# A change to a kernel

A Trainium2 kernel in raw Bass. Each change is traced through the code before it is run; then its result is given, and at the end why.

## The inputs

From the reference program:

~~~python
D_MODEL = 1024
BATCH = 1
SEQ = 256
DEPTH = 1
FOX_HEADS = 8
FOX_HEAD_DIM = 64
FOX_WIDTH = FOX_HEADS * FOX_HEAD_DIM
RET_HEADS = 4
RET_HEAD_DIM = 128
RET_WIDTH = RET_HEADS * RET_HEAD_DIM
MIX_WIDTH = FOX_WIDTH + RET_WIDTH
D_FF = 4 * D_MODEL
Q_BLOCK = 128
RET_CHUNK = 128
ROPE_BASE = 10000.0
EPS = 1e-6
N_MOD = 6
IN_COLS = 4 * FOX_WIDTH + FOX_HEADS + 4 * RET_WIDTH
DEPTH_2 = 2
NSA_HEADS = 8
NSA_KV_GROUPS = 2
NSA_HPG = NSA_HEADS // NSA_KV_GROUPS
NSA_HEAD_DIM = 64
NSA_WIDTH = NSA_HEADS * NSA_HEAD_DIM
NSA_KV_WIDTH = NSA_KV_GROUPS * NSA_HEAD_DIM
NSA_N_KV = 6
CMP_BLOCK = 32
CMP_STRIDE = 16
SEL_BLOCK = 64
SEL_TOP_N = 16
WINDOW = 512
NSA_QBLOCK = 64
POOL_WINDOWS = (2, 4, 8, 16)
POOL_GROUPS = len(POOL_WINDOWS)
POOL_WIDTH = D_MODEL - NSA_WIDTH
POOL_GROUP_DIM = POOL_WIDTH // POOL_GROUPS
A_IN = NSA_WIDTH + NSA_N_KV * NSA_KV_WIDTH + 3 * NSA_HEADS + POOL_WIDTH
GLA_HEADS = 4
GLA_KEY_WIDTH = D_MODEL // 2
GLA_VAL_WIDTH = D_MODEL
GLA_GATE_RANK = 16
def setup_inputs(seed=0):
    out = dict(first_inputs(seed))
    for name, value in second_inputs(seed + 1).items():
        if name != "x":
            out[name + "_2"] = value
    return out
def setup_inputs(seed=0):
    import zlib
    import numpy as np
    out = dict(_drawn_inputs(seed))
    spreads = {}
    factors = {'q_norm_gain': 8.0,
     'k_norm_gain': 8.0,
     'fox_out_gain': 8.0,
     'ret_out_gain': 7.239,
     'a_cmp_pos_2': 7.672,
     'a_cmp_b1_2': 54.69,
     'c_gate_b_2': 5.543}
    for name, (base, spread) in spreads.items():
        noise = np.random.default_rng([zlib.crc32(name.encode()), seed]).standard_normal(out[name].shape)
        drawn = base * np.exp(spread * noise) if base else spread * noise
        out[name] = __import__('jax').numpy.asarray(drawn.astype(out[name].dtype))
    for name, factor in factors.items():
        out[name] = (out[name] * factor).astype(out[name].dtype)
    return out
~~~

## The kernel

This version passes the check below. Parts that the changes do not touch are left out, as marked.

~~~python
from contextlib import ExitStack
import concourse.bass as bass
from concourse import mybir
F32 = mybir.dt.float32
F32R = mybir.dt.float32r
BF16 = mybir.dt.bfloat16
ACT = mybir.ActivationFunctionType
ALU = mybir.AluOpType
AX = mybir.AxisListType.X
P = 128
D = 1024
S = 256
NT = S // P
KC = D // P
# ... lines 15 to 20 left out
RAW = 6
SPL = 6
LEAD = 3
BLK = 4
KPT = 2
FFB = 256
MLP_STEPS = FF // FFB
MLP_TILES = 4 * MLP_STEPS
# ... lines 29 to 35 left out
T_IN = 0
T_OUT = T_IN + BLK * len(W_IN)
T_MLP0 = T_OUT + 2 * BLK
T_AIN = T_MLP0 + MLP_TILES
# ... lines 40 to 45 left out
FIRST_BLOCKS = 3
FIRST = [(b, q) for q in range(BLK) for b in range(FIRST_BLOCKS)]
ADA_ORDER = [1, 0, 2, 4, 3, 5]
# ... lines 49 to 64 left out
RAW_SEQ = raw_plan()
W_AT = [r for r, (kind, n) in enumerate(RAW_SEQ) if kind == "w"]
ADA_AT = [r for r, (kind, n) in enumerate(RAW_SEQ) if kind == "ada"]
# ... lines 68 to 75 left out
C_ID, C_TRI, C_NEG, C_M01, C_MNG, C_HM = 0, 128, 384, 512, 542, 572
# ... lines 77 to 79 left out
C_SBUF = C_MIX + 512
# ... lines 81 to 83 left out
NCMP = 15
# ... lines 85 to 128 left out
def block_program(nc, dram, out):
    with ExitStack() as ctx:
        def sb(name, shape, dt=F32):
            return ctx.enter_context(nc.sbuf_tensor(name, shape, dt))
        def sem(name):
            return ctx.enter_context(nc.semaphore(name))
# ... lines 135 to 140 left out
        acc = sb("acc", [P, 6 * D])
        rows = sb("rows", [P, 2, D])
        proj = sb("proj", [P, NT, 3072])
        qT = sb("qT", [P, 2 * D])
        kT = sb("kT", [P, 2 * D])
# ... lines 146 to 148 left out
        pr = sb("pr", [P, 2, 512])
        prT = sb("prT", [P, 2, 512])
        cst = sb("cst", [P, C_SBUF])
        tab = sb("tab", [P, 1536])
# ... lines 153 to 157 left out
        cvec = sb("cvec", [P, 4, KC])
# ... lines 159 to 161 left out
        modc = sb("modc", [P, 4 * BLK])
        xT = qT[:, :].rearrange("p (k s) -> p k s", k=KC)
        qkgain = sb("qkgain", [64, 3])
# ... lines 165 to 173 left out
        nsm = sb("nsm", [64, 194])
# ... lines 175 to 179 left out
        AT = ctx.enter_context(nc.psum_tensor("AT", [P, 4, 512], F32))
        ident = cst[:, C_ID:C_ID + P]
        raw_full = [sem(f"raw_full{i}") for i in range(RAW)]
        hi_done = sem("hi_done")
        raw_done = sem("raw_done")
        w_used = sem("w_used")
        half_done = sem("half_done")
        prod_done = sem("prod_done")
        bank_free = [sem("bank_free0"), sem("bank_free1")]
        ld_c, ld_cst, ld_row, ld_tab, ld_sel, ld_sm = [sem(n) for n in (
            "ld_c", "ld_cst", "ld_row", "ld_tab", "ld_sel", "ld_sm")]
        ld_x = [sem("ld_x0"), sem("ld_x1")]
# ... lines 192 to 197 stand in the diff
        var_ready, rstd_ready = sem("var_ready"), sem("rstd_ready")
        sq_done = sem("sq_done")
        sc_free = sem("sc_free")
        src_ready = sem("src_ready")
        tr_done, hThi_done, hTlo_done = sem("tr_done"), sem("hThi_done"), sem("hTlo_done")
        wsm_hi_done, wsm_done = sem("wsm_hi_done"), sem("wsm_done")
        dseq, aseq = sem("dseq"), sem("aseq")
        gt_abs, gt_ln, gt_min, gt_sig = [sem(n) for n in ("gt_abs", "gt_ln", "gt_min", "gt_sig")]
        ffT_mm, ffT_done, ff_mm, ff_abs, ff_ln, ff_done, cum_mm, cum_done = [sem(n) for n in (
            "ffT_mm", "ffT_done", "ff_mm", "ff_abs", "ff_ln", "ff_done", "cum_mm", "cum_done")]
        qk_norm, hd_tr, hd_done = sem("qk_norm"), sem("hd_tr"), sem("hd_done")
        at_mm, at_max, at_exp, at_tr, at_trd, at_pv, at_out = [sem(n) for n in (
            "at_mm", "at_max", "at_exp", "at_tr", "at_trd", "at_pv", "at_out")]
        rope_done, rt_tr, rt_done, rs_mm, rp_done, rv_mm = [sem(n) for n in (
# ... lines 212 to 216 left out
        nt_tr, nt_done, kb_done, c_mm, c_z, c_e, c_gel, c2_mm, c2_done, cs_mm, cs_sub, cs_exp, cs_p = [sem(n) for n in (
            "nt_tr", "nt_done", "kb_done", "c_mm", "c_z", "c_e", "c_gel", "c2_mm", "c2_done", "cs_mm", "cs_sub",
            "cs_exp", "cs_p")]
        ct_tr, ct_done, cv_mm, pm_mm, pm_done, py_mm, pl_hi, pl_lo, at_w, on_hi, on_lo = [sem(n) for n in (
            "ct_tr", "ct_done", "cv_mm", "pm_mm", "pm_done", "py_mm", "pl_hi", "pl_lo", "at_w", "on_hi", "on_lo")]
        ld_mix, ld_nsm, ld_nsa, ld_gla = sem("ld_mix"), sem("ld_nsm"), sem("ld_nsa"), sem("ld_gla")
# ... lines 223 to 228 left out
        def bank(pb, t):
            if pb == 2:
                return AT[:, 2 + t, :]
            return PJ[:, 2 * (1 - pb if pb < 2 else pb % 2) + t, :]
        B_IN, B_OUT = 0, 8
        B_MLP0, B_AIN = 10, 12
# ... lines 235 to 237 left out
        FQ, FK, FV, OG, RV, RG = 0, 512, 1024, 1536, 2048, 2560
        RQ, RK = RG, FK
        VCB, PCT, CSB = 1816, 2328, 2584
# ... lines 241 to 250 stand in the diff
        NSA_O = (3, 0)
# ... lines 252 to 267 left out
        raw_slot = lambda r: raw[:, r % RAW, :]
# ... lines 269 to 358 left out
        def _(pool):
# ... lines 360 to 395 left out
            pool.dma_start(tab[:, :], dram["bands_c"]).then_inc(ld_tab, 16)
# ... lines 397 to 399 left out
                bcast(rows[:, 1, :], dram[b][n // 2]).then_inc(ld_row, 16)
# ... lines 401 to 408 stand in the diff
                           dram["a_cmp_w2_2"][0].rearrange("i e d -> e i d")).then_inc(ld_nsm, 16)
# ... lines 410 to 417 stand in the diff
                rsqrt(S_LN + t, 1)
            pool.wait_ge(pl_lo, 4)
            pool.wait_ge(on_lo, 2)
            bcast(acc[:, GB:GB + 512], dram["c_gate_b_2"][0]).then_inc(ld_gla, 16)
            bcast(acc[:, NG:NG + 256], dram["c_norm_g_2"][0]).then_inc(ld_gla, 16)
# ... lines 423 to 444 left out
        def _(act):
            order = [0]
            def link(ins):
                order[0] += 1
                ins.then_inc(aseq, 1)
                act.wait_ge(aseq, order[0])
            nxt = [0]
            def hi_to(s1):
                while nxt[0] <= s1:
                    s = nxt[0]
                    r = raw_of(s)
                    act.wait_ge(raw_full[r % RAW], raw_full_at(r))
                    if s >= SPL:
                        act.wait_ge(w_used, s - SPL + 1)
                    nc.scalar.activation(whi[:, s % SPL, :], raw_slot(r), ACT.Copy).then_inc(hi_done, 1)
                    nxt[0] += 1
# ... lines 461 to 475 left out
            def mod_row_out(n):
                for j in range(2):
                    act.wait_ge(mod_mm, 2 * n + 2)
                    i = ADA_ORDER[n]
                    nc.scalar.activation(acc[:, i * D + 512 * j:i * D + 512 * (j + 1)],
                                         AT[:, (0, 2, 0, 0, 0, 2)[n] + j, :], ACT.Copy).then_inc(mod_row, 1)
            gates = [0]
            def gate_ln(zs, es):
                for z, e in zip(zs, es):
                    nc.scalar.activation(e, z, ACT.Abs).then_inc(gt_abs, 1)
                gates[0] += NT
                act.wait_ge(gt_abs, gates[0])
                for e in es:
                    ins = nc.scalar.activation(e, e, ACT.Exp, scale=-1.0)
                link(ins)
                for e in es:
                    nc.scalar.activation(e, e, ACT.Ln, bias=1.0).then_inc(gt_ln, 1)
            def gate_sig(k, e):
                act.wait_ge(gt_min, k + 1)
                nc.scalar.activation(e, e, ACT.Exp).then_inc(gt_sig, 1)
# ... lines 496 to 554 left out
            for q in range(4):
                act.wait_ge(xt_tr, q + 1)
                nc.scalar.activation(xT[:, 4 * (q % 2):4 * (q % 2) + 4, rows_of(q // 2)],
# ... lines 558 to 563 stand in the diff
                    how = dict(scale=modc[:, c + 2:c + 3], bias=modc[:, c:c + 1])
                    nc.scalar.activation(hT_hi[:, k, :], xT[:, k, :], ACT.Identity, **how).then_inc(h0_hi, 1)
# ... lines 566 to 576 left out
            act.dma_start(bfor[:, :], dram["b_forget"].broadcast_to([P, 8])).then_inc(ld_sm, 16)
            act.dma_start(qkgain[:, 0:1], dram["q_norm_gain"].rearrange("a d -> d a"),
                          allow_slow_non_contiguous=True).then_inc(ld_sm, 16)
# ... lines 580 to 586 stand in the diff
            nc.scalar.activation(qkgain[:, 2:3], qkgain[:, 0:1], ACT.Copy, scale=0.125).then_inc(cast_done, 1)
            nc.scalar.activation(wsm2[:, :, 0:8], wsm[:, :, 0:8], ACT.Copy).then_inc(wsm_hi_done, 1)
            def ff_turned():
                act.wait_ge(ffT_mm, 1)
                nc.scalar.activation(lfT[:, :], AT[0:16, 0, 0:S], ACT.Copy).then_inc(ffT_done, 1)
# ... lines 592 to 595 left out
            def head_squares(b):
                act.wait_ge(w_used, T_IN + 10 + b)
                for t in range(NT):
                    if b > 0:
                        act.wait_ge(sc_free, 2 * (b - 1) + t + 1)
                    nc.scalar.activation(sc[:, t, :], bank(b, t), ACT.Square).then_inc(sq_done, 1)
            def minus_cum():
                act.wait_ge(cum_mm, 1)
                act.wait_ge(acc_zero, 4)
# ... lines 605 to 628 stand in the diff
            def block_out(pb, s_end, col, n=512, scale=1.0):
                act.wait_ge(w_used, s_end)
                for t in range(NT):
                    nc.scalar.activation(proj[:, t, col:col + n], bank(pb, t)[:, 0:n], ACT.Copy, scale=scale)\
                        .then_inc(bank_free[pb % 2], 1)
            def exps(n):
                br, t, heads = GROUPS[n]
                act.wait_ge(at_max, n + 1)
                if n >= 2:
                    act.wait_ge(at_tr, n - 1)
                w = 512 // len(heads)
                for u, h in enumerate(heads):
                    ins = nc.scalar.activation(pr[:, n % 2, u * w:(u + 1) * w], AT[:, S_BANK[n], u * w:(u + 1) * w],
                                               ACT.Exp, bias=nmax[:, n % 2, u:u + 1],
                                               accum_out=rsum[:, t, 8 * br + h:8 * br + h + 1])
                ins.then_inc(at_exp, 1)
            def fox_squares(t):
                act.wait_ge(at_out, t + 1)
                act.wait_ge(sc_free, 4 + t)
                nc.scalar.activation(sc[:, 0, :], proj[:, t, FQ:FQ + 512], ACT.Square).then_inc(sq_done, 1)
            def turned_out(f):
                t = f % 2
                act.wait_ge(rt_tr, f + 1)
                nc.scalar.activation(rows[:, f // 2, :].rearrange("d (h s) -> d h s", h=4)[:, :, rows_of(t)],
                                     AT[:, f % 2, :].rearrange("d (h s) -> d h s", h=4),
                                     ACT.Copy).then_inc(rt_done, 1)
            def ret_squares(t):
                act.wait_ge(rv_mm, 4)
                act.wait_ge(sc_free, 6)
                for h in range(4):
# ... lines 659 to 679 stand in the diff
                30: [lambda: mod_row_out(3)],
                31: [lambda: gates_ln(7, RG), lambda: gate_sig(2, proj[:, 0, RG:RG + 512]),
# ... lines 682 to 705 left out
            mod_row_out(5)
            hi_to(T_AIN + 1)
# ... lines 708 to 716 stand in the diff
                t, j = (f - 3) // 2, (f - 3) % 2
# ... lines 718 to 724 stand in the diff
                ins.then_inc(c_z, 1)
# ... lines 726 to 752 left out
            def nsa_hi(t):
                act.wait_ge(at_pv, PV_DONE[1][t])
                act.wait_ge(cv_mm, 1)
                act.wait_ge(w_used, T_AOUT)
# ... lines 757 to 764 stand in the diff
                9: [lambda f=f: q_out(f) for f in (5, 6)],
                10: [lambda: exps(6)],
# ... lines 767 to 848 left out
        def _(dve):
            order = [0]
            def link(ins):
                order[0] += 1
                ins.then_inc(dseq, 1)
                dve.wait_ge(dseq, order[0])
            tt, ts, stt = nc.vector.tensor_tensor, nc.vector.tensor_scalar, nc.vector.scalar_tensor_tensor
            heads8 = lambda a: a.rearrange("p (h d) -> p h d", h=8)
            wide = lambda a, d: a.unsqueeze(2).broadcast_to([P, a.shape[1], d])
            nxt, last_ada = [0], [-1]
            def lo_to(s1):
                raw_to(W_AT[s1 + 1] if s1 + 1 < T_END else len(RAW_SEQ))
            def raw_to(end):
                while nxt[0] < end:
                    r = nxt[0]
                    kind, n = RAW_SEQ[r]
                    if kind == "w":
                        dve.wait_ge(hi_done, n + 1)
                        tt(wlo[:, n % SPL, :], raw_slot(r), whi[:, n % SPL, :].bitcast(F32),
# ... lines 868 to 886 stand in the diff
                    nxt[0] += 1
# ... lines 888 to 894 left out
            def quarter_lo(n, q):
                t, j = QUARTERS[n][q]
                dve.wait_ge(hThi_done, units(n) + q + 1)
                hi, lo = split_dst(n, j)
                tt(lo[:, :, rows_of(t)], tr_bank(n, t, j).rearrange("p (c s) -> p c s", c=4),
                   hi[:, :, rows_of(t)].bitcast(F32), ALU.subtract).then_inc(hTlo_done, 1)
# ... lines 901 to 954 left out
            def gate_min(k, z, e):
                dve.wait_ge(gt_ln, k + 1)
                return stt(e, z, 0.0, e, ALU.min, ALU.subtract).then_inc(gt_min, 1)
# ... lines 958 to 994 left out
            link(nc.vector.reciprocal(cvec[:, 2, :], cvec[:, 1, :]))
            link(tt(cvec[:, 3, :], cvec[:, 2, :], cvec[:, 0, :], ALU.mult))
# ... lines 997 to 1007 stand in the diff
                    dve.wait_ge(h0_32, k + 1)
                    tt(hT_lo[:, k, :], pr[:, g % 2, S * (k % 2):S * (k % 2 + 1)], hT_hi[:, k, :].bitcast(F32),
# ... lines 1010 to 1018 stand in the diff
            dve.wait_ge(wsm_hi_done, 1)
            tt(wsm2[:, :, 8:16], wsm[:, :, 0:8], wsm2[:, :, 0:8].bitcast(F32), ALU.subtract).then_inc(wsm_done, 1)
            def ff_start():
                dve.wait_ge(ff_mm, 1)
                lf2 = lambda k: lf[:, k, :].rearrange("p (t h) -> p t h", t=NT)
                link(tt(lf2(0), AT[:, 0, 0:16].rearrange("p (t h) -> p t h", t=NT),
                        bfor[:, :].unsqueeze(1).broadcast_to([P, NT, 8]), ALU.add))
                stt(lf[:, 1, :], lf[:, 0, :], -1.0, lf[:, 0, :], ALU.mult, ALU.max).then_inc(ff_abs, 1)
# ... lines 1027 to 1033 stand in the diff
                    ins = nc.vector.tensor_reduce(stat[:, c:c + 8], heads8(sc[:, t, :]), AX, ALU.add)
# ... lines 1035 to 1040 stand in the diff
                    tt(heads8(proj[:, t, FQ + 512 * b:FQ + 512 * (b + 1)]), heads8(bank(b, t)),
# ... lines 1042 to 1047 stand in the diff
                if n >= 2:
                    dve.wait_ge(at_exp, n - 1)
                nc.vector.tensor_reduce(nmax[:, n % 2, 0:u], AT[:, S_BANK[n], :].rearrange("p (u k) -> p u k", u=u),
                                        AX, ALU.max, negate=True).then_inc(at_max, 1)
            def probs_out(n):
                dve.wait_ge(at_tr, n + 1)
                if n >= 2:
                    dve.wait_ge(at_pv, n - 1)
                nc.vector.tensor_copy(prT[:, n % 2, :], AT[:, 2, :]).then_inc(at_trd, 1)
# ... lines 1057 to 1063 stand in the diff
                dve.wait_ge(sq_done, sq)
                ins = nc.vector.tensor_reduce(stat[:, col:col + n], sc[:, 0, :].rearrange("p (h d) -> p h d", h=n),
                                              AX, ALU.add)
                ins.then_inc(sc_free, 1)
                dve.wait_ge(sc_free, k)
                variance(col, n, width)
            def fox_final(t):
                rstd_wait()
                o = proj[:, t, FQ:FQ + 512]
                link(tt(heads8(o), heads8(o), wide(rstd[:, S_FO + 8 * t:S_FO + 8 * t + 8], 64), ALU.mult))
# ... lines 1074 to 1085 stand in the diff
                dve.wait_ge(hd_tr, 8)
                for t in range(NT):
# ... lines 1088 to 1095 left out
                    ins.then_inc(bank_free[b % 2], 1)
                    dve.wait_ge(bank_free[b % 2], 2 * (b // 2) + t + 1)
                    link(tt(proj[:, t, dst:dst + 512], sc[:, 0, :], sc[:, 1, :], ALU.add))
# ... lines 1099 to 1108 stand in the diff
                    variance(S_RO + 4 * t, 4, P)
                dve.wait_ge(hd_tr, 8)
# ... lines 1111 to 1116 left out
            def ret_gates():
# ... lines 1118 to 1121 left out
            def ret_final():
                for t in range(NT):
                    o = proj[:, t, FK:FK + 512]
                    dve.wait_ge(bank_free[1], 2 * 3 + t + 1)
# ... lines 1126 to 1140 stand in the diff
            })
# ... lines 1142 to 1173 left out
            for t in range(NT):
                for h in range(2):
                    add_gated(B_MLP0, t, h, (T_AIN, T_AIN), mod(5)).then_inc(src_ready, 1)
                for j in range(2):
# ... lines 1178 to 1194 stand in the diff
                link(tt(gel[:, 1, :], gel[:, 0, :], gel[:, 0, :], ALU.mult))
                link(ts(gel[:, 1, :], gel[:, 1, :], 0.044715, 1.0, ALU.mult, ALU.add))
# ... lines 1197 to 1384 left out
        def _(pe):
# ... lines 1386 to 1571 left out
            def softmax_scores(n):
                br, t, heads = GROUPS[n]
                fox = n < NF
                before = [g for g in range(0 if fox else NF, n) if S_BANK[g] == S_BANK[n]]
# ... lines 1576 to 1578 left out
                for u, h in enumerate(heads):
# ... lines 1580 to 1584 left out
                    ins = mm(o[:, kw - P:kw], identb[:, :], negb[:, :], start=False, stop=True)
                ins.then_inc(at_mm, 1)
            def prob_transposes(n):
                pe.wait_ge(at_exp, n + 1)
                if n >= NF:
                    pe.wait_ge(at_w, n - NF + 1)
                if n >= 1:
                    pe.wait_ge(at_trd, n)
# ... lines 1593 to 1604 left out
            def quarters(n, src, qs, waits=()):
                def run():
                    for q in qs:
# ... lines 1608 to 1617 stand in the diff
                small(8, ffT_mm)
            def forget_turn():
# ... lines 1620 to 1623 left out
            def cumulate():
                pe.wait_ge(ff_done, 1)
                for p0, c0 in ((64, 0), (96, S)):
                    mm(AT[p0:p0 + 8, 1, c0:c0 + S], lf[:, 4, 0:8], cst[:, C_TRI:C_TRI + S], start=True, stop=False)
                    ins = mm(AT[p0:p0 + 8, 1, c0 + P:c0 + S], lf[:, 4, 8:16], cst[:, C_TRI:C_TRI + P],
# ... lines 1629 to 1649 stand in the diff
                softmax_scores(n)
            def fox_values(n):
                if n == 0:
                    pe.wait_ge(bank_free[0], 4)
# ... lines 1654 to 1681 left out
            def ret_scores(h):
                pe.wait_ge(rt_done, 4)
                if h >= 2:
                    pe.wait_ge(rp_done, h - 1)
                q, k = rows[:, 0, h * S:(h + 1) * S], rows[:, 1, h * S:(h + 1) * S]
                mm(AT[:, h % 2, 0:S], k[:, 0:P], q, start=True, stop=True)
                mm(AT[:, h % 2, S:S + P], k[:, P:S], q[:, P:S], start=True, stop=True).then_inc(rs_mm, 1)
            def ret_values(h):
                pe.wait_ge(rp_done, h + 1)
# ... lines 1691 to 1701 stand in the diff
            def shift_row():
                pe.wait_ge(mod_row, 4)
# ... lines 1704 to 1721 stand in the diff
            for q in range(4):
# ... lines 1723 to 1757 left out
            def nsa_transposes(f):
# ... lines 1759 to 1769 stand in the diff
                    pe.wait_ge(at_trd, NF + 1)
                    srcs = [proj[:, t, 1024 + 64 * g:1024 + 64 * (g + 1)] for g in range(2) for t in range(NT)]
# ... lines 1772 to 1786 stand in the diff
                mm(AT[0:64, 0, 64:94], nsm[:, 66:130], gel[:, 5, 0:30], start=True, stop=True)
# ... lines 1788 to 1987 left out
def kernel(**inputs):
# ... lines 1989 to 1993 left out
    arrays, dram = {}, {}
    for name, a in list(((n, inputs[n]) for n in _INS)) + list(constants().items()):
        a = _np.ascontiguousarray(a)
        arrays[f"in_{name}_dram"] = a
        dram[name] = nc.dram_tensor(f"in_{name}_dram", a.shape, _mybir.dt.from_np(a.dtype), kind="ExternalInput").ap()
# ... lines 1999 to 2002 left out
~~~

## The check

Each version is built for the chip and then run in the instruction-level simulator with its race detector on. The run must end, and the outputs must be finite and agree with the reference within bounds. A version can fail by a data race, a semaphore race, a deadlock, NaN or inf, wrong values, a read of memory that it has not written, or a refusal by the build. The simulator fills memory that was never written with NaN and refuses most reads of bytes that still belong to an earlier tile.

## Change 1, to the kernel above

~~~diff
--- before.py
+++ after.py
@@ -192,6 +192,7 @@
         acc_zero, ld_bada, ld_bada2 = sem("acc_zero"), sem("ld_bada"), sem("ld_bada2")
         xn_done, xt_tr, xt_done, modc_done = sem("xn_done"), sem("xt_tr"), sem("xt_done"), sem("modc_done")
         h0_hi, h0_32, h0_lo = sem("h0_hi"), sem("h0_32"), sem("h0_lo")
+        ada_even = sem("ada_even")
         exp_c = sem("exp_c")
         cast_done = sem("cast_done")
         mod_mm, mod_row = sem("mod_mm"), sem("mod_row")
@@ -241,10 +242,11 @@
         RT_, GVR = 1816, 2840
         N_U = 1304
         N_GT = 1280
-        KB, POOLW = 4096, 5056
+        KB, KPOS, POOLW, KDUP = 2048, 3008, 5056, 1304
         LOGA, ST, GB, NG, GW2 = 0, 1024, 4096, 4608, 4864
         S_N1, S_FQ, S_FK, S_FO, S_RO, S_N2, S_LN, S_GO = 0, 2, 18, 34, 50, 58, 62, 70
         GRP = [(0, [0, 1, 2, 3]), (0, [4, 5, 6, 7]), (1, [0, 1]), (1, [2, 3]), (1, [4, 5]), (1, [6, 7])]
+        HEAD_ORDER = [0, 1, 4, 5, 2, 3, 6, 7]
         GROUPS = [(br, t, heads) for br in (0, 0, 1) for t, heads in GRP]
         NF = len(GRP)
         S_BANK = [0, 1, 0, 1, 0, 1] + [1] * 12
@@ -401,8 +403,6 @@
             load_ln(0)
             rsqrt(S_N2, 1)
             rsqrt(S_N2 + 1, 1)
-            pool.dma_start(nsm[:, 0:64].rearrange("d (i j) -> d i j", i=2),
-                           dram["a_cmp_pos_2"][0].rearrange("i j d -> d i j"), allow_slow_non_contiguous=True).then_inc(ld_nsm, 16)
             pool.dma_start(nsm[:, 64:66], dram["a_cmp_b1_2"][0].rearrange("i e -> e i"),
                            allow_slow_non_contiguous=True).then_inc(ld_nsm, 16)
             pool.dma_start(nsm[:, 66:194].rearrange("e (i d) -> e i d", i=2),
@@ -410,8 +410,11 @@
             pool.dma_start(pscale[:, :], dram["a_pool_scale_2"].rearrange("a (g d) -> d (a g)", d=P),
                            allow_slow_non_contiguous=True).then_inc(ld_nsm, 16)
             pool.wait_ge(src_ready, units(4))
-            pool.dma_start(acc[0:64, 0:4096].rearrange("d (i j e) -> d i j e", i=2, j=32),
-                           dram["a_cmp_w1_2"][0].rearrange("i (j d) e -> d i j e", d=64)).then_inc(ld_nsa, 16)
+            pool.dma_start(acc[:, 0:KB].rearrange("p (i m e) -> p i m e", i=2, m=16),
+                           dram["a_cmp_w1_2"][0].rearrange("i (m p) e -> p i m e", p=P)).then_inc(ld_nsa, 16)
+            pool.dma_start(acc[:, KPOS:KPOS + 32].rearrange("p (i m) -> p i m", i=2),
+                           dram["a_cmp_pos_2"][0].rearrange("i (m a) d -> (a d) i m", a=2),
+                           allow_slow_non_contiguous=True).then_inc(ld_nsa, 16)
             pool.dma_start(acc[:, POOLW:POOLW + 512].rearrange("c (g d) -> c g d", g=4),
                            dram["a_pool_w_2"][0].rearrange("g c d -> c g d")).then_inc(ld_nsa, 16)
             for t in range(NT):
@@ -558,6 +561,11 @@
                                      PJ[:, q, :].rearrange("p (c s) -> p c s", c=4), ACT.Copy).then_inc(xt_done, 1)
             act.wait_ge(xt_done, 4)
             def h_quarter(g):
+                act.wait_ge(mod_mm, g + 1)
+                c = 4 * g
+                nc.scalar.activation(modc[:, c:c + 2], AT[:, 0, c:c + 2], ACT.Copy)
+                nc.scalar.activation(modc[:, c + 2:c + 4], AT[:, 0, c + 2:c + 4], ACT.Identity, bias=1.0)\
+                    .then_inc(modc_done, 1)
                 act.wait_ge(modc_done, g + 1)
                 for k in (2 * g, 2 * g + 1):
                     c = 2 * g + k
@@ -580,7 +588,7 @@
             act.dma_start(qkgain[:, 1:2], dram["k_norm_gain"].rearrange("a d -> d a"),
                           allow_slow_non_contiguous=True).then_inc(ld_sm, 16)
             for g in range(1, BLK):
-                hi_to(FIRST_BLOCKS * g)
+                hi_to(FIRST_BLOCKS * g + 1)
                 h_quarter(g)
                 hi_to(FIRST_BLOCKS * g + 2)
             act.wait_ge(ld_sm, 64)
@@ -605,24 +613,19 @@
                 nc.scalar.activation(kT[64:72, :].rearrange("r (h s) -> r h s", h=8),
                                      AT[64:72, 1, 0:S].unsqueeze(1).broadcast_to([8, 8, S]), ACT.Copy,
                                      scale=-1.0).then_inc(cum_done, 1)
-            def cum_rows():
-                act.wait_ge(cum_mm, 1)
-                act.wait_ge(ld_sel, 32)
-                nc.scalar.activation(qT[96:104, :].rearrange("r (h s) -> r h s", h=8),
-                                     AT[96:104, 1, S:2 * S].unsqueeze(1).broadcast_to([8, 8, S]), ACT.Copy)\
-                    .then_inc(cum_done, 1)
             def probs_out(n):
                 act.wait_ge(at_tr, n + 1)
                 if n >= 2:
                     act.wait_ge(at_pv, n - 1)
                 nc.scalar.activation(prT[:, n % 2, :], AT[:, 2, :], ACT.Copy).then_inc(at_trd, 1)
             def heads_out(f):
-                t, j = (f // 2) % 2, f % 2
+                h = HEAD_ORDER[f]
+                t, j = (h // 2) % 2, h % 2
                 act.wait_ge(hd_tr, f + 1)
                 if f == 0:
                     act.wait_ge(cast_done, 3)
-                dst = (qT if f < 4 else kT)[0:64, :].rearrange("d (h s) -> d h s", h=8)
-                gain = qkgain[:, 2:3] if f < 4 else qkgain[:, 1:2]
+                dst = (qT if h < 4 else kT)[0:64, :].rearrange("d (h s) -> d h s", h=8)
+                gain = qkgain[:, 2:3] if h < 4 else qkgain[:, 1:2]
                 nc.scalar.activation(dst[:, 4 * j:4 * j + 4, rows_of(t)],
                                      AT[0:64, 2 + f % 2, :].rearrange("d (h s) -> d h s", h=4), ACT.Copy,
                                      scale=gain).then_inc(hd_done, 1)
@@ -659,21 +662,26 @@
                     ins = nc.scalar.activation(sc[:, t, h * P:(h + 1) * P], AT[:, 2 + t, h * P:(h + 1) * P], ACT.Square,
                                                accum_out=stat[:, S_RO + 4 * t + h:S_RO + 4 * t + h + 1])
                 ins.then_inc(sq_done, 1)
+            def fox_gates():
+                act.wait_ge(bank_free[1], 4)
+                gate_ln([proj[:, t, OG:OG + 512] for t in range(NT)], [proj[:, t, RV:RV + 512] for t in range(NT)])
             def gates_ln(b, col):
                 act.wait_ge(w_used, T_IN + BLK * (b + 1))
                 gate_ln([bank(b, t) for t in range(NT)], [proj[:, t, col:col + 512] for t in range(NT)])
             tiles(T_IN, T_OUT, {
                 9: [lambda: head_squares(0), ff_turned], 10: [lambda: head_squares(1), ff_logs],
-                11: [lambda: block_out(2, T_IN + 12, FV)], 12: [minus_cum, cum_rows],
-                13: [lambda f=f: heads_out(f) for f in range(4)],
-                14: [lambda f=f: heads_out(f) for f in range(4, 8)],
-                15: [lambda: exps(0)], 16: [lambda: probs_out(0), lambda: exps(1)],
-                17: [lambda: probs_out(1), lambda: exps(2), lambda: hi_to(T_IN + 21), lambda: gates_ln(3, OG)],
-                18: [lambda: probs_out(2), lambda: exps(3), lambda: fox_squares(0)],
-                19: [lambda: probs_out(3), lambda: exps(4), lambda: gate_sig(0, proj[:, 0, OG:OG + 512]),
-                     lambda: gate_sig(1, proj[:, 1, OG:OG + 512])],
-                20: [lambda: probs_out(4), lambda: exps(5)], 21: [lambda: probs_out(5)],
-                22: [lambda: turned_out(0), lambda: turned_out(1), lambda: fox_squares(1)], 23: [lambda: mod_row_out(2)],
+                11: [lambda: block_out(2, T_IN + 12, FV)],
+                12: [lambda: heads_out(0), lambda: heads_out(1), minus_cum],
+                13: [lambda: heads_out(2), lambda: heads_out(3)],
+                14: [lambda: heads_out(4), lambda: heads_out(5), lambda: exps(0)],
+                15: [lambda: heads_out(6), lambda: heads_out(7), lambda: exps(1)],
+                16: [lambda: probs_out(0), lambda: exps(2), lambda: block_out(3, T_IN + 16, OG)],
+                17: [lambda: probs_out(1), lambda: exps(3)], 18: [lambda: probs_out(2), lambda: exps(4)],
+                19: [lambda: probs_out(3), lambda: exps(5), lambda: fox_squares(0)], 20: [lambda: probs_out(4)],
+                21: [lambda: probs_out(5), fox_gates],
+                22: [lambda: turned_out(0), lambda: turned_out(1), lambda: fox_squares(1)],
+                23: [lambda: mod_row_out(2), lambda: gate_sig(0, proj[:, 0, RV:RV + 512]),
+                     lambda: gate_sig(1, proj[:, 1, RV:RV + 512])],
                 26: [lambda: turned_out(2), lambda: turned_out(3), lambda: quarter_hi(1, 0), lambda: quarter_hi(1, 1)],
                 27: [lambda: block_out(6, T_IN + 28, RV)],
                 29: [lambda: ret_squares(0), lambda: ret_squares(1)],
@@ -708,9 +716,18 @@
             for q in range(4):
                 quarter_hi(3, q)
                 hi_to(T_AIN + 3) if q == 1 else None
-            def nt_out(f, dst):
+            def keys_out():
+                act.wait_ge(w_used, T_AIN + 4)
+                for t in range(NT):
+                    nc.scalar.activation(
+                        proj[:, t, KDUP:KDUP + 512].rearrange("p (c a d) -> p c a d", c=4, a=2),
+                        bank(B_AIN, t)[:, 0:256].rearrange("p (c d) -> p c d", c=4).unsqueeze(2).broadcast_to([P, 4, 2, 64]),
+                        ACT.Copy)
+                    nc.scalar.activation(proj[:, t, 768:1024], bank(B_AIN, t)[:, 256:512], ACT.Copy)\
+                        .then_inc(bank_free[B_AIN % 2], 1)
+            def nt_out(f, dst, n=64):
                 act.wait_ge(nt_tr, f + 1)
-                b = AT[0:64, 2 if f == 7 else 2 + f % 2, :]
+                b = AT[0:n, 2 if f == 7 else 2 + f % 2, :]
                 nc.scalar.activation(dst, b if len(dst.shape) == 2 else b.rearrange("d (h s) -> d h s", h=4),
                                      ACT.Copy).then_inc(nt_done, 1)
             def q_out(f):
@@ -718,7 +735,7 @@
                 nt_out(f, qT[0:64, :].rearrange("d (h s) -> d h s", h=8)[:, 4 * j:4 * j + 4, rows_of(t)])
             def hidden_bias():
                 act.wait_ge(c_mm, 1)
-                act.wait_ge(ld_nsm, 64)
+                act.wait_ge(ld_nsm, 48)
                 for i in range(2):
                     ins = nc.scalar.activation(gel[:, 0, 30 * i:30 * i + 30], AT[0:64, 0, 32 * i:32 * i + 30], ACT.Identity,
                                                bias=nsm[:, 64 + i:65 + i])
@@ -757,8 +774,8 @@
                 nc.scalar.activation(hT_hi[:, 0:4, rows_of(t)], AT[:, NSA_O[t], :].rearrange("p (c s) -> p c s", c=4),
                                      ACT.Copy).then_inc(on_hi, 1)
             tiles(T_AIN, T_AOUT, {
-                3: [lambda: block_out(B_AIN, T_AIN + 4, 512)],
-                4: [lambda f=f: nt_out(f, kT[0:64, f * 512:(f + 1) * 512]) for f in range(2)],
+                3: [keys_out],
+                4: [lambda f=f: nt_out(f, kT[:, f * 512:(f + 1) * 512], P) for f in range(2)],
                 5: [lambda: nt_out(2, kT[0:64, 1024:1536])],
                 7: [lambda: block_out(B_AIN + 1, T_AIN + 8, 0, scale=0.125), hidden_bias],
                 8: [gelu_exp] + [lambda f=f: q_out(f) for f in (3, 4)],
@@ -868,19 +885,24 @@
                            ALU.subtract).then_inc(raw_done, 1)
                     else:
                         dve.wait_ge(raw_full[r % RAW], raw_full_at(r))
-                        if last_ada[0] >= 0:
-                            dve.wait_ge(raw_done, last_ada[0] + 1)
-                        last_ada[0] = r
+                        before, last_ada[0] = last_ada[0], r
                         if n < ADA_FIRST:
                             g, q = divmod(n, 4)
-                            sums = acc[:, 512 * g:512 * (g + 1)]
-                            for k in range(2):
-                                ins = stt(sums, raw_slot(r)[:, 512 * k:512 * (k + 1)],
-                                          cvec[:, 3, 2 * q + k:2 * q + k + 1], sums, ALU.mult, ALU.add)
-                                if k == 0:
-                                    link(ins)
-                            ins.then_inc(raw_done, 1)
+                            even, odd = acc[:, 512 * g:512 * (g + 1)], prT[:, g % 2, :]
+                            if q:
+                                dve.wait_ge(ada_even, n)
+                            stt(even, raw_slot(r)[:, 0:512], cvec[:, 3, 2 * q:2 * q + 1], even, ALU.mult, ALU.add)\
+                                .then_inc(ada_even, 1)
+                            c = cvec[:, 3, 2 * q + 1:2 * q + 2]
+                            if q == 0:
+                                if g >= 2:
+                                    dve.wait_ge(mod_mm, g - 1)
+                                ts(odd, raw_slot(r)[:, 512:], c, None, ALU.mult).then_inc(raw_done, 1)
+                            else:
+                                dve.wait_ge(raw_done, before + 1)
+                                stt(odd, raw_slot(r)[:, 512:], c, odd, ALU.mult, ALU.add).then_inc(raw_done, 1)
                         else:
+                            dve.wait_ge(raw_done, before + 1)
                             sums = acc[:, ADA_ORDER[n // KC] * D:(ADA_ORDER[n // KC] + 1) * D]
                             stt(sums, raw_slot(r), cvec[:, 3, n % KC:n % KC + 1], sums, ALU.mult, ALU.add)\
                                 .then_inc(raw_done, 1)
@@ -997,11 +1019,6 @@
             for t in range(NT):
                 dve.wait_ge(sq_done, t + 1)
                 variance(S_N1 + t, 1, D)
-            def mod_columns(g):
-                dve.wait_ge(mod_mm, g + 1)
-                c = 4 * g
-                nc.vector.tensor_copy(modc[:, c:c + 2], AT[:, 0, c:c + 2])
-                ts(modc[:, c + 2:c + 4], AT[:, 0, c + 2:c + 4], 1.0, None, ALU.add).then_inc(modc_done, 1)
             def h_low(g):
                 for k in (2 * g, 2 * g + 1):
                     dve.wait_ge(h0_hi, k + 1)
@@ -1010,9 +1027,7 @@
                        ALU.subtract).then_inc(h0_lo, 1)
             dve.wait_ge(ld_bada, 32)
             for g in range(BLK):
-                raw_to(ADA_AT[4 * g + 3] + 1)
-                mod_columns(g)
-                raw_to(W_AT[FIRST_BLOCKS * g] + 1)
+                raw_to(W_AT[FIRST_BLOCKS * g + (g > 0)] + 1)
                 h_low(g)
                 raw_to(W_AT[FIRST_BLOCKS * g + 2] + 1)
             dve.wait_ge(ld_bada2, 16)
@@ -1027,7 +1042,7 @@
             def ff_end():
                 dve.wait_ge(ff_ln, 1)
                 stt(lf[:, 4, :], lf[:, 0, :], 0.0, lf[:, 3, :], ALU.min, ALU.subtract).then_inc(ff_done, 1)
-            def head_norm(b, col, sq0):
+            def head_norm(b, col, sq0, between=None):
                 for t in range(NT):
                     c = col + 8 * t
                     dve.wait_ge(sq_done, sq0 + t + 1)
@@ -1035,6 +1050,7 @@
                     ins.then_inc(sc_free, 1)
                     dve.wait_ge(sc_free, 2 * b + t + 1)
                     variance(c, 8, 64)
+                between() if between else None
                 for t in range(NT):
                     c = col + 8 * t
                     rstd_wait()
@@ -1042,6 +1058,11 @@
                        wide(rstd[:, c:c + 8], 64), ALU.mult).then_inc(qk_norm, 1)
                     dve.wait_ge(qk_norm, 2 * b + t + 1)
                     dve.nop().then_inc(bank_free[1 - b], 1)
+            def cum_rows():
+                dve.wait_ge(cum_mm, 1)
+                dve.wait_ge(ld_sel, 32)
+                nc.vector.tensor_copy(qT[96:104, :].rearrange("r (h s) -> r h s", h=8),
+                                      AT[96:104, 1, S:2 * S].unsqueeze(1).broadcast_to([8, 8, S])).then_inc(cum_done, 1)
             def maxima(n):
                 u = len(GROUPS[n][2])
                 dve.wait_ge(at_mm, n + 1)
@@ -1057,7 +1078,7 @@
             def fox_out(t):
                 dve.wait_ge(at_pv, PV_DONE[0][t])
                 link(nc.vector.reciprocal(rinv[:, t, 0:8], rsum[:, t, 0:8]))
-                dve.wait_ge(hd_tr, 4)
+                dve.wait_ge(hd_tr, 8)
                 tt(heads8(proj[:, t, FQ:FQ + 512]), heads8(AT[:, 3, :]), wide(rinv[:, t, 0:8], 64), ALU.mult)\
                     .then_inc(at_out, 1)
             def squares_summed(sq, col, n, width, k):
@@ -1074,12 +1095,10 @@
                 dve.wait_ge(ld_mix, 64)
                 link(tt(o, o, fgain, ALU.mult))
                 dve.wait_ge(gt_sig, t + 1)
-                tt(o, o, proj[:, t, OG:OG + 512], ALU.mult).then_inc(src_ready, 1)
+                tt(o, o, proj[:, t, RV:RV + 512], ALU.mult).then_inc(src_ready, 1)
             def out_gates():
                 for t in range(NT):
-                    ins = gate_min(t, bank(3, t), proj[:, t, OG:OG + 512])
-                    dve.wait_ge(gt_min, t + 1)
-                    dve.nop().then_inc(bank_free[1], 1)
+                    gate_min(t, proj[:, t, OG:OG + 512], proj[:, t, RV:RV + 512])
             def rotate(b, dst, k):
                 dve.wait_ge(w_used, T_IN + BLK * (b + 1))
                 dve.wait_ge(ld_mix, 64)
@@ -1099,10 +1118,9 @@
                     dve.nop().then_inc(rope_done, 1)
             def decayed(h):
                 dve.wait_ge(rs_mm, h + 1)
-                if h >= 2:
-                    dve.wait_ge(rv_mm, h - 1)
-                tt(pr[:, h % 2, 0:S], AT[:, h % 2, 0:S], tab[:, S * h:S * (h + 1)], ALU.mult)
-                tt(pr[:, h % 2, S:S + P], AT[:, h % 2, S:S + P], tab[:, S * h:S * h + P], ALU.mult).then_inc(rp_done, 1)
+                p_ = (pr, prT)[h // 2][:, h % 2, :]
+                tt(p_[:, 0:S], AT[:, h % 2, 0:S], tab[:, S * h:S * (h + 1)], ALU.mult)
+                tt(p_[:, S:S + P], AT[:, h % 2, S:S + P], tab[:, S * h:S * h + P], ALU.mult).then_inc(rp_done, 1)
             def ret_norm():
                 for t in range(NT):
                     dve.wait_ge(sq_done, 8 + t + 1)
@@ -1126,15 +1144,16 @@
                     dve.wait_ge(gt_sig, 2 + t + 1)
                     tt(o, o, proj[:, t, RG:RG + 512], ALU.mult).then_inc(src_ready, 1)
             tiles(T_IN, T_OUT, {
-                9: [lambda: head_norm(0, S_FQ, 2)], 10: [ff_start, lambda: head_norm(1, S_FK, 4)], 11: [ff_end],
-                15: [lambda: maxima(0)], 16: [lambda: maxima(1)], 17: [lambda: maxima(2)],
-                18: [lambda: fox_out(0), lambda: maxima(3), out_gates, lambda: squares_summed(7, S_FO, 8, 64, 5)],
-                19: [lambda: maxima(4), lambda: rotate(4, RQ, 0)], 20: [lambda: maxima(5)],
-                22: [lambda: fox_out(1), lambda: squares_summed(8, S_FO + 8, 8, 64, 6)], 23: [lambda: fox_final(0)],
-                24: [lambda: rotate(5, RK, 1), lambda: fox_final(1)],
-                27: [lambda: quarter_lo(1, 0), lambda: quarter_lo(1, 1), lambda: decayed(0), lambda: decayed(1)], 28: [lambda: decayed(2), lambda: decayed(3)],
-                29: [ret_norm],
-31: [ret_gates, ret_final],
+                9: [lambda: head_norm(0, S_FQ, 2), ff_start], 10: [lambda: head_norm(1, S_FK, 4, ff_end)],
+                12: [cum_rows], 14: [lambda: maxima(0)], 15: [lambda: maxima(1)], 16: [lambda: maxima(2)],
+                17: [lambda: maxima(3)], 18: [lambda: fox_out(0), lambda: maxima(4)],
+                19: [lambda: maxima(5), lambda: squares_summed(7, S_FO, 8, 64, 5)], 20: [lambda: rotate(4, RQ, 0)],
+                22: [lambda: fox_out(1), out_gates],
+                23: [lambda: squares_summed(8, S_FO + 8, 8, 64, 6), lambda: fox_final(0)],
+                24: [lambda: fox_final(1), lambda: rotate(5, RK, 1)],
+                27: [lambda: decayed(0), lambda: decayed(1), lambda: quarter_lo(1, 0), lambda: quarter_lo(1, 1)],
+                28: [lambda: decayed(2), lambda: decayed(3)],
+                30: [ret_norm], 31: [ret_gates, ret_final],
             })
             tiles(T_OUT, T_OUT + 4, {
                 1: [lambda: quarter_lo(1, 2), lambda: quarter_lo(1, 3)],
@@ -1178,17 +1197,18 @@
                     quarter_lo(3, 2 * t + j)
                 lo_to(T_AIN + 3)
             def block_keys():
-                dve.wait_ge(ld_nsa, 32)
-                dve.wait_ge(ld_nsm, 64)
+                dve.wait_ge(ld_nsa, 48)
+                dve.wait_ge(ld_nsm, 48)
                 for i in range(2):
                     dve.wait_ge(nt_done, i + 1)
-                    src = kT[0:64, i * 512:(i + 1) * 512].rearrange("d (g c j) -> d j g c", g=2, j=16)
-                    dst = (acc if i == 0 else qT)[0:64, (KB if i == 0 else 0):(KB if i == 0 else 0) + 960]
-                    dst = dst.rearrange("d (b j g c) -> d b j g c", b=2, j=16, g=2)
-                    for b in range(2):
-                        pos = nsm[:, 32 * i + 16 * b:32 * i + 16 * b + 16]
-                        ins = tt(dst[:, b], src[:, :, :, b:b + NCMP],
-                                 pos.unsqueeze(2).unsqueeze(3).broadcast_to([64, 16, 2, NCMP]), ALU.add)
+                    for a in range(2):
+                        own = slice(64 * a, 64 * a + 64)
+                        src = kT[own, i * 512:(i + 1) * 512].rearrange("d (g c j) -> d j g c", g=2, j=16)
+                        dst = acc[own, KB + 480 * i:KB + 480 * (i + 1)].rearrange("d (b m g c) -> d b m g c", b=2, m=8, g=2)
+                        for b in range(2):
+                            pos = acc[own, KPOS + 16 * i + 8 * b:KPOS + 16 * i + 8 * b + 8]
+                            ins = tt(dst[:, b], src[:, a::2, :, b:b + NCMP],
+                                     pos.unsqueeze(2).unsqueeze(3).broadcast_to([64, 8, 2, NCMP]), ALU.add)
                     ins.then_inc(kb_done, 1)
             def gelu_start():
                 dve.wait_ge(c_z, 1)
@@ -1608,10 +1628,15 @@
                         transposes(n, q, src, waits)
                 return run
             def mod_sums(g):
-                pe.wait_ge(raw_done, ADA_AT[4 * g + 3] + 1)
-                for i in range(4):
-                    ins = mm(AT[:, 0, 4 * g + i:4 * g + i + 1], acc[:, 512 * g + P * i:512 * g + P * (i + 1)],
-                             cst[:, C_TRI + P:C_TRI + P + 1], start=True, stop=True)
+                for k in range(2):
+                    if k == 0:
+                        pe.wait_ge(ada_even, 4 * (g + 1))
+                    else:
+                        pe.wait_ge(raw_done, ADA_AT[4 * g + 3] + 1)
+                    for i in range(4):
+                        a = acc[:, 512 * g + P * i:512 * g + P * (i + 1)] if k == 0 else prT[:, g % 2, P * i:P * (i + 1)]
+                        ins = mm(AT[:, 0, 4 * g + i:4 * g + i + 1], a, cst[:, C_TRI + P:C_TRI + P + 1],
+                                 start=k == 0 and i == 0, stop=k == 1, skip_group_check=True)
                 ins.then_inc(mod_mm, 1)
             def forget_logits():
                 pe.wait_ge(wsm_done, 1)
@@ -1629,21 +1654,24 @@
                              start=False, stop=True)
                 ins.then_inc(cum_mm, 1)
             def head_transposes(f):
-                t, j = (f // 2) % 2, f % 2
-                pe.wait_ge(qk_norm, 2 * (f // 4) + t + 1)
+                n = HEAD_ORDER[f]
+                t, j = (n // 2) % 2, n % 2
+                pe.wait_ge(qk_norm, 2 * (n // 4) + t + 1)
                 if f == 0:
                     pe.wait_ge(bank_free[0], 4)
                 if f >= 2:
                     pe.wait_ge(hd_done, f - 1)
-                c0 = FQ if f < 4 else FK
+                c0 = FQ if n < 4 else FK
                 for a in range(4):
                     h = 4 * j + a
                     ins = nc.tensor.transpose(AT[0:64, 2 + f % 2, a * P:(a + 1) * P],
                                               proj[:, t, c0 + 64 * h:c0 + 64 * (h + 1)], ident)
                 ins.then_inc(hd_tr, 1)
             def fox_scores(n):
+                if n == 2:
+                    pe.wait_ge(hd_done, 8)
                 if n == 0:
-                    pe.wait_ge(hd_done, 8)
+                    pe.wait_ge(hd_done, 4)
                     pe.wait_ge(cum_done, 2)
                     pe.wait_ge(ld_sel, 32)
                     pe.wait_ge(cast_done, 3)
@@ -1691,11 +1719,12 @@
                 if h == 0:
                     pe.wait_ge(bank_free[0], 8)
                     pe.wait_ge(hTlo_done, units(1) + 2)
+                p_ = (pr, prT)[h // 2][:, h % 2, :]
                 v = lambda t: proj[:, t, RV + h * P:RV + (h + 1) * P]
                 o = slice(h * P, (h + 1) * P)
-                mm(AT[:, 2, o], pr[:, h % 2, 0:P], v(0), start=True, stop=True)
-                mm(AT[:, 3, o], pr[:, h % 2, P:S], v(0), start=True, stop=False)
-                mm(AT[:, 3, o], pr[:, h % 2, S:S + P], v(1), start=False, stop=True).then_inc(rv_mm, 1)
+                mm(AT[:, 2, o], p_[:, 0:P], v(0), start=True, stop=True)
+                mm(AT[:, 3, o], p_[:, P:S], v(0), start=True, stop=False)
+                mm(AT[:, 3, o], p_[:, S:S + P], v(1), start=False, stop=True).then_inc(rv_mm, 1)
             def scale_row():
                 pe.wait_ge(rp_done, 4)
                 mod_bcast(3, 0)
@@ -1704,18 +1733,19 @@
                 mod_bcast(4, 0)
             S_, T_, V_ = fox_scores, prob_transposes, fox_values
             between = {
-                9: [forget_logits], 10: [forget_turn], 12: [cumulate],
-                13: [lambda f=f: head_transposes(f) for f in range(4)],
-                14: [lambda f=f: head_transposes(f) for f in range(4, 8)],
-                15: [lambda: S_(0)], 16: [lambda: T_(0), lambda: S_(1)],
-                17: [lambda: V_(0), lambda: T_(1), lambda: S_(2)], 18: [lambda: V_(1), lambda: T_(2), lambda: S_(3)],
-                19: [lambda: V_(2), lambda: T_(3), lambda: S_(4)], 20: [lambda: V_(3), lambda: T_(4), lambda: S_(5)],
-                21: [lambda: V_(4), lambda: T_(5)],
+                9: [forget_logits], 10: [forget_turn],
+                12: [cumulate, lambda: head_transposes(0), lambda: head_transposes(1)],
+                13: [lambda: head_transposes(2), lambda: head_transposes(3)],
+                14: [lambda: S_(0), lambda: head_transposes(4), lambda: head_transposes(5)],
+                15: [lambda: S_(1), lambda: head_transposes(6), lambda: head_transposes(7)],
+                16: [lambda: T_(0), lambda: S_(2)], 17: [lambda: V_(0), lambda: T_(1), lambda: S_(3)],
+                18: [lambda: V_(1), lambda: T_(2), lambda: S_(4)], 19: [lambda: V_(2), lambda: T_(3), lambda: S_(5)],
+                20: [lambda: V_(3), lambda: T_(4)], 21: [lambda: V_(4), lambda: T_(5)],
                 22: [lambda: V_(5), lambda: turn(0), lambda: turn(1)], 23: [gate_row],
                 26: [lambda: turn(2), lambda: turn(3), fox_quarters],
                 27: [lambda: ret_scores(0), lambda: ret_scores(1)],
-                28: [lambda: ret_values(0), lambda: ret_scores(2), lambda: ret_values(1), lambda: ret_scores(3)],
-                29: [lambda: ret_values(2), lambda: ret_values(3)],
+                28: [lambda: ret_scores(2), lambda: ret_scores(3)],
+                29: [lambda h=h: ret_values(h) for h in range(4)],
                 30: [scale_row],
             }
             pe.wait_ge(ld_cst, 16)
@@ -1759,11 +1789,11 @@
                 if f < 3:
                     pe.wait_ge(bank_free[0], 2 * (B_AIN // 2) + 2)
                     srcs = [proj[:, t, 512 + P * f + 64 * g:512 + P * f + 64 * (g + 1)] for g in range(2) for t in range(NT)]
+                    if f < 2:
+                        srcs = [proj[:, t, KDUP + P * (2 * f + g):KDUP + P * (2 * f + g + 1)] for g in range(2) for t in range(NT)]
                 elif f < 7:
                     t, j = (f - 3) // 2, (f - 3) % 2
                     pe.wait_ge(bank_free[1], 2 * ((B_AIN + 1) // 2) + 2)
-                    if f == 3:
-                        pe.wait_ge(c_mm, 1)
                     srcs = [proj[:, t, 64 * (4 * j + a):64 * (4 * j + a + 1)] for a in range(4)]
                 else:
                     pe.wait_ge(bank_free[0], 2 * ((B_AIN + 2) // 2) + 2)
@@ -1772,15 +1802,14 @@
                 if 2 <= f < 7:
                     pe.wait_ge(nt_done, f - 1)
                 for c, a in enumerate(srcs):
-                    ins = nc.tensor.transpose(AT[0:64, 2 if f == 7 else 2 + f % 2, c * P:(c + 1) * P], a, ident)
+                    ins = nc.tensor.transpose(AT[0:P if f < 2 else 64, 2 if f == 7 else 2 + f % 2, c * P:(c + 1) * P], a, ident)
                 ins.then_inc(nt_tr, 1)
             def compress():
                 for i in range(2):
                     pe.wait_ge(kb_done, i + 1)
-                    kb = (acc if i == 0 else qT)[0:64, (KB if i == 0 else 0):(KB if i == 0 else 0) + 960]
-                    for j in range(32):
-                        ins = mm(AT[0:64, 0, 32 * i:32 * i + 30], acc[0:64, 2048 * i + 64 * j:2048 * i + 64 * (j + 1)],
-                                 kb[:, 30 * j:30 * (j + 1)], start=j == 0, stop=j == 31)
+                    for m in range(16):
+                        ins = mm(AT[0:64, 0, 32 * i:32 * i + 30], acc[:, 1024 * i + 64 * m:1024 * i + 64 * (m + 1)],
+                                 acc[:, KB + 480 * i + 30 * m:KB + 480 * i + 30 * (m + 1)], start=m == 0, stop=m == 15)
                 ins.then_inc(c_mm, 1)
             def compress2():
                 pe.wait_ge(c_gel, 2)
~~~

### Trace

1. The hunks in order.
- New semaphore `ada_even`.
- `KB` moves to 2048 in `acc`. `KPOS` = 3008 and `KDUP` = 1304 are new, and so is `HEAD_ORDER`.
- Pool: the pos load into `nsm` goes (`ld_nsm` 64 to 48). w1 is laid out on 128 partitions and pos goes to `acc` (`ld_nsa` 32 to 48).
- ACT: `h_quarter` takes over the `modc` writes from AT bank 0, and `hi_to` goes one tile further.
- `cum_rows` moves from ACT to DVE. `heads_out` is permuted.
- `fox_gates` uses OG as z and RV as e. The ACT schedule is rewritten, and `keys_out`/`nt_out` use 128 partitions.
- DVE: ada sums are split between `acc` and `prT`. `head_norm` gets `between`, `decayed` uses `pr`/`prT`, the schedule is rewritten, and `block_keys` works in two halves.
- PE: `mod_sums` makes two accumulating passes. Head transposes are permuted, `fox_scores` waits are split, and `compress` takes 16 steps.

2. Ada split. For n = 0 (g=0, q=0), even does `acc += raw*c` and increments `ada_even` to 1; odd does `ts(odd, ..., ALU.mult)` into `prT[:,0,:]`, so it writes before any read. For n = 1, even waits `ada_even` >= 1 and odd waits `raw_done` >= before+1. For n = 8 (g=2, q=0), odd reuses `prT` half 0 behind `mod_mm` >= 1, which is `mod_sums(0)`. For n = 15, even waits 15. VectorE is a strict FIFO, so `raw_done` on odd also covers even's read of the raw slot. The bias already in `acc` enters once. This is sound.

3. `mod_sums` in PSUM. Only k=0, i=0 has `start`. The Trainium skill's PSUM page says that clears the bits of the whole bank, so columns 4g+1 to 4g+3 overwrite on first touch, and the k=1 pass adds to all four. Older columns lose bits, not data. The signature of `mm` is left out, so acceptance of `skip_group_check` cannot be read here.

4. Does ACT's read of bank 0 for g meet `mod_sums(g+1)`? ACT waits `mod_mm` >= g+1, copies, then does the `h0_hi` writes. Main tiles of quarter g need those, and DVE's `h_low(g)` waits `h0_hi` before its second `raw_to`. The exact position of `mod_sums` among PE's tiles and `raw_plan` are left out. What is printed shows no conflict.

5. Compression. Row m*128+p of w1 gives j = 2m + p//64 and d = p%64. pos `(m a) d -> (a d)` gives the same split. `block_keys` takes `src[:, a::2, :, b:b+15]`, so j = 16b+2m'+a and m = 8b+m'; the pos column is `KPOS+16i+8b`. dst has 2·8·2·15 = 480 columns, and `compress` reads `KB+480*i+30*m`. `KB` ends at 3008, where `KPOS` begins, and w1 ends at 2048. It agrees.

6. `keys_out` writes each 64-column key chunk c = 2f+g twice at `KDUP+128c`, and the transposes of 128 columns yield both halves of `kT`. `KDUP` ends at 1816 and overlaps `N_U`. `N_U` belongs to a later block, behind these transposes on PE. Removing `if f == 3: pe.wait_ge(c_mm, 1)` fits, since `qT` no longer holds block keys. Three loads give `ld_nsm` 48 and three give `ld_nsa` 48, which the printed waits match; any other waiter is left out.

7. `cum_rows` on DVE writes `qT[96:104]` behind `cum_mm` and `ld_sel` 32. ACT's `minus_cum` reads partitions 64 to 71 of the same bank, another quadrant, which the skill's PSUM page allows. `cum_done` >= 2 needs both increments.

8. Gates. Block 3's `block_out` gives `bank_free[1]` its third and fourth increments, and `fox_gates` waits 4. RV serves as scratch until `block_out(6)` at 27. Before that, ACT's `turned_out(2)` at 26 waits for PE's turn of `rotate(5)`, which DVE issues after `fox_final(1)`. The scratch is free in time. `sc` is handled likewise: `fox_squares(1)` waits `at_out` 2, which follows `rotate(4)`; `squares_summed(8)` precedes `rotate(5)`.

9. `decayed(2)` and `decayed(3)` write `prT` instead of `pr`, so the `rv_mm` wait for reuse is not needed; the last earlier readers of `prT` are the fox values, done before `fox_out(1)`.

10. Head order with the scores. f = 0..3 are q t0 and k t0, f = 4..7 are q t1 and k t1. S_(0) and S_(1) belong to t = 0, so `hd_done` >= 4 suffices for `qT`/`kT` data; S_(2) waits 8.

11. That wait had a second duty: AT banks 2 and 3. Head transpose f writes `AT[0:64, 2 + f % 2, ...]`, and `probs_out` copies `AT[:, 2, :]`, so probability transposes land in bank 2. Formerly S_(0) waited `hd_done` 8 before any T_. Now does anything order `heads_out(6)`, which reads bank 2, before T_(0)?
- PE slot 15: S_(1), head_transposes(6) to bank 2 (waits `hd_done` 5), head_transposes(7) to bank 3 (waits `hd_done` 6).
- PE slot 16: `[lambda: T_(0), lambda: S_(2)]`. T_(0) waits `at_exp` >= 1; the `at_trd` wait applies only for n >= 1. S_(2) waits `hd_done` 8, after T_(0).
- ACT slot 14: heads_out(4), heads_out(5), exps(0). ACT slot 15: heads_out(6), heads_out(7), exps(1).
So `at_exp` = 1 is posted by exps(0), before `heads_out(6)` is issued, and PE's greatest knowledge is `hd_done` 6. The read by `heads_out(6)` posts 7.

12. Could a weight tile between PE slots 15 and 16 supply the order? Tile 16 needs its hi and lo parts. With `LEAD = 3`, and `hi_to(T_AIN+3)` issued before the A tiles begin, ACT's conversion of tile 16 would precede slot 15, hence `heads_out(6)`; the body of `tiles` is left out. Block 4 reuses PJ 0 and 1, whose `bank_free[0]` count of 4 is met at slot 11. DVE's `maxima(1)` depends on S_(1), not on `heads_out(6)`. No printed edge reaches it. The rest of `prob_transposes` is left out, but its printed waits hold nothing on `hd_done`.

13. Consequence: PE may write partitions 0 to 63 of bank 2 while ACT still reads the head transpose. It is a write after read on the same bytes, and a bank collision under the skill's rule by bank × quadrant. Bank 3 is safe, because V_(0) comes at slot 17, after S_(2) waits 8.

14. Remaining: the chain `fox_final(0)` → `gate_sig(0)` → `mod_row_out(2)` → `gate_row` needs row 2's ada sums before DVE slot 23. `raw_plan` is left out, and no cycle is visible.

15. Weighing: arithmetic, layouts and counts agree. The unordered pair T_(0) against `heads_out(6)` on AT bank 2 is the one fault found, and it comes in the first attention phase, before anything doubtful later. The forecast is a data race there; the doubt is a hidden wait in the omitted lines.

Verdict before the run: it fails with a data race (chance of passing: 22 in 100).

### Result

The version failed with a data race.

~~~text
PsumBankConflict: PSUM bank conflict (core 0): Activation READ(AT) and the earlier PE WRITE(AT) both use PSUM bank 6, partitions 0-31, and nothing orders them: the earlier instruction is PE instruction #326 and engine Activation is only synchronized with PE instructions through #306.
Prior Instruction I-5089 :  PE Matmult out=[dt.float32@AT_set+1408:[[2048, 128], [1, 128]]] in=[dt.float32@cst_set:[[1100, 128], [1, 128]], dt.float32@pr_set+384:[[1024, 128], [1, 128]]] start_tensor_calc=True stop_tensor_calc=True is_transpose=True tile_size=(128, 128) tile_position=(0, 0)  update:S[at_tr]++1
Current Instruction I-1453 : ACT Activation wait:S[hd_tr]>=7 out=[dt.float32@kT_set+128:[[2048, 64], [256, 4], [1, 128]]] in=[dt.float32@AT_set+1024:[[2048, 64], [1, 512]], 0, dt.float32@qkgain_set+1:[[3, 64], [1, 1]], 0] func=ActivationFunctionType.Copy  update:S[hd_done]++1
~~~

## Trying a fix

Steps 11 and 13 found this fault. The prior write, `AT` column 1408 from `pr` column 384 with `at_tr`, is the last transpose of T_(0). The current read, waiting `hd_tr` >= 7, is `heads_out(6)` on `AT[:, 2]`, bank 6. T_(0) needs `hd_done` 8 before it writes.

~~~diff
--- before.py
+++ after.py
@@ -1606,4 +1606,6 @@
                 ins.then_inc(at_mm, 1)
             def prob_transposes(n):
+                if n == 0:
+                    pe.wait_ge(hd_done, 8)
                 pe.wait_ge(at_exp, n + 1)
                 if n >= NF:
~~~

`heads_out(6)` and `heads_out(7)` post `hd_done` 7 and 8 before T_(0) may write bank 2. Their inputs come from transposes that PE issues in slot 15, ahead of T_(0), and ACT issues both copies without needing T_(0), so the wait closes no cycle. S_(2) keeps its wait and V_(0) still follows it in bank 3. The remaining risk is a second fault behind the first, in the new slot order or the compression buffers, where many lines are left out. Chance of passing: 66 in 100.

The patched version passed the check.

The run confirms that the pair is ordered in the simulator; the patched version was not run on a chip. The patch cures the fault. "T_(0) needs `hd_done` 8" overstates it: `heads_out(6)` posts 7, and 7 would do. Waiting for 8 gives up only a possible overlap of T_(0) with `heads_out(7)`, while S_(0) and S_(1) keep their early start. The printed code shows no other place to mend.

## Why change 1 failed

The deciding rule is that two engines need an order between their accesses to one PSUM bank and quadrant; the Trainium skill's PSUM page states it. In the kernel before the change, `fox_scores(0)` waited `hd_done` 8 and stood ahead of `T_(0)` on PE. On a chip, an overlap would give `PSUM_COLLISION` and wrong reads, and a write that came first would put probabilities into `kT`.

The trace in hindsight. Step 11 decided it, and step 13 drew the consequence for bank 2. Steps 12 and 15 left open a hidden wait in omitted lines, such as the rest of `prob_transposes` or the body of `tiles`. The message settles that no such edge orders the pair: Activation is synchronized with PE only through #306, while the write is #326, and that write came first in the run.

Steps 3, 4 and 14 leaned on the unprinted `mm`, `raw_plan` and schedule. The patched version keeps those lines and passes, which clears them for the simulator only.

To carry over. When a wait is lowered or moved later so that a consumer can start early, list every PSUM bank and quadrant that the old wait also guarded, and check that the accesses of different engines to each are still ordered, the next write after the last read among them.
